# Two-layer transformer-style block with gated mixers and Strassen feed-forward products

A Trainium2 kernel in Tile, and a series of changes to it. Each change is traced through the code, then its result is given.

The kernel streams the projection and feed-forward weights as [128, 4, 512] fp32 tiles through the `raw` and `rawq` pools, and `Weights.cast` splits each into a rounded part and a remainder in `hl`, so that TensorE forms three products per operand pair. `chunk` and `strassen` accumulate into four one-bank tags of `acc`; `strassen` replaces eight block products by seven, whose combined weights are built in four quad tags of `rawq`. `take` hands out the weights in a planned feed order and runs the casts two feeds ahead, while `room` decides when the next load may be issued. ScalarE and VectorE evacuate the banks, apply activations, gates and normalization, and split results for the next projection; `later` and `tick` place that work among the matmuls. Tile orders this through tile dependences, slot releases and the edges that `bank` adds.

## The inputs

The reference program's inputs, by name, type and shape:

~~~text
x: float32 [1, 256, 2048]
ev_w_in: float32 [1, 2048, 3072]
ev_ln_v_g: float32 [1, 1024]
ev_ln_v_b: float32 [1, 1024]
ev_w_s: float32 [1, 8, 128, 128]
ev_b_s: float32 [1, 8, 128]
ev_w_pool: float32 [1, 4, 256, 256]
ev_pool_scale: float32 [1, 1024]
ev_w_out: float32 [1, 2048, 2048]
od_w_in: float32 [1, 2048, 8192]
od_norm_g: float32 [1, 2048]
od_w_out: float32 [1, 2048, 2048]
lb_param: float32 [2, 2048]
ffn_w_up: float32 [2, 2048, 11264]
ffn_conv_w: float32 [2, 3, 11264]
ffn_conv_b: float32 [2, 11264]
ffn_w_down: float32 [2, 5632, 2048]
ln1_g: float32 [2, 2048]
ln1_b: float32 [2, 2048]
ln2_g: float32 [2, 2048]
ln2_b: float32 [2, 2048]
~~~

## The kernel

This version passes the check below.

~~~python
from contextlib import ExitStack
import numpy as np
import concourse.bass as bass
import concourse.tile as tile
from concourse import mybir
from concourse._compat import with_exitstack
F32 = mybir.dt.float32
F32R = mybir.dt.float32r
BF16 = mybir.dt.bfloat16
U8 = mybir.dt.uint8
AF = mybir.ActivationFunctionType
ALU = mybir.AluOpType
AX = mybir.AxisListType
PSUM = bass.MemoryType.PSUM
P = 128
S = 256
D = 2048
DFF = 5632
NF = DFF // P
EPS = 1e-5
ALPHA = float(np.float32(4.0 ** 0.25))
WIN = (2, 4, 8, 16)
SKEW = 3
UNIT = ("P1", "s", "P2", "s", "P3", "o", "P7", "o", "P6", "o", "P5", "o", "P4", "s", "s")
BUFS = 3
class Weights:
    def __init__(self, nc, raw, hl, ahead):
        self.nc, self.raw, self.hl, self.ahead = nc, raw, hl, ahead
        self.feeds, self.loads = [], ([], [])
        self.n_load = [0, 0]
        self.phase = self.open = 0
        self.n_cast = self.n_take = self.n_prep = 0
        self.ring = {}
        self.done = {}
        self.on_pool = set()
    def _load(self, ap, tag):
        r = {"ap": ap, "tag": tag, "last": None, "tile": None, "then": None, "phase": self.phase}
        self.loads[tag != "w"].append(r)
        return r
    def _feed(self, r, uses=(), prep=None):
        n = len(self.feeds)
        for u in (r, *uses):
            u["last"] = n
        self.feeds.append({"r": r, "prep": prep})
    def std(self, aps):
        for ap in aps:
            self._feed(self._load(ap, "w"))
    def quad(self, aps, rest, others=()):
        nc = self.nc
        r12, r11, r22, r21 = (self._load(aps[i], f"q{i}") for i in (3, 0, 2, 1))
        rest, others = iter(rest), iter(others)
        def flat(r):
            return r["tile"].rearrange("p k n -> p (k n)")
        def t3():
            nc.gpsimd.dma_start(flat(r12), flat(r22), accum_op=ALU.add)
        def t2():
            nc.vector.tensor_tensor(out=r11["tile"], in0=r11["tile"], in1=r12["tile"], op=ALU.add)
            nc.gpsimd.dma_start(flat(r21), flat(r11), accum_op=ALU.add)
        def t1():
            nc.vector.tensor_tensor(out=r22["tile"], in0=r11["tile"], in1=r22["tile"], op=ALU.subtract)
        r22["then"] = t3
        products = {"P1": (r11,), "P2": (r21,), "P3": (r22,), "P7": (r12,), "P6": (r11, (r12, r21), t2),
                    "P5": (r22, (r11,), t1), "P4": (r21, (r11,))}
        for f in UNIT:
            if f in products:
                self._feed(*products[f])
            else:
                ap = next(rest if f == "s" else others, None)
                if ap is not None:
                    self.std([ap])
    def load(self, pieces=1, between=None, kind=0):
        r = self.loads[kind][self.n_load[kind]]
        tag = r["tag"]
        r["tile"] = w = self.raw[kind].tile([P, 4, 512], F32, name=f"w{kind}_{self.n_load[kind]}", tag=tag)
        n = 4 // pieces
        for k in range(0, 4, n):
            if between is not None:
                between(k)
            self.nc.sync.dma_start(w[:, k:k + n].rearrange("p k n -> p (k n)"),
                                   r["ap"][:, k * 512:(k + n) * 512])
        if r["then"]:
            r["then"]()
        self.ring.setdefault(tag, []).append(r)
        self.n_load[kind] += 1
    def room(self, kind):
        if kind not in self.raw or self.n_load[kind] == len(self.loads[kind]):
            return False
        r = self.loads[kind][self.n_load[kind]]
        if kind and r["phase"] != self.open:
            return False
        tag = r["tag"]
        ring = self.ring.get(tag, [])
        n = 1 if kind else BUFS
        return len(ring) < n or ring[-n]["last"] < self.n_cast
    def prep(self, upto):
        while self.n_prep < min(len(self.feeds), upto):
            p = self.feeds[self.n_prep]["prep"]
            if p:
                p()
            self.n_prep += 1
    def cast(self, pieces=1, between=None):
        i = self.n_cast
        w = self.feeds[i]["r"]["tile"]
        h = self.hl.tile([P, 4, 512], F32R, name=f"wh{i}", tag="wh")
        l = self.hl.tile([P, 4, 512], F32R, name=f"wl{i}", tag="wl")
        if i in self.on_pool:
            pieces, eng = 4, self.nc.gpsimd
        else:
            eng = self.nc.vector
        n = 4 // pieces
        self.prep(i + 1)
        for k in range(0, 4, n):
            if between is not None:
                between(k)
            sl = slice(k, k + n)
            self.nc.scalar.activation(h[:, sl], w[:, sl], AF.Copy)
            if k == 0:
                self.prep(i + 2)
            eng.tensor_tensor(out=l[:, sl], in0=w[:, sl], in1=h[:, sl].bitcast(F32), op=ALU.subtract)
        self.done[i] = (h, l)
        self.n_cast += 1
    def more(self):
        for kind in (1, 0):
            while self.room(kind):
                self.load(kind=kind)
    def take(self):
        i = self.n_take
        self.more()
        while self.n_cast < min(len(self.feeds), i + 1 + self.ahead):
            self.cast()
            self.more()
        self.n_take += 1
        return self.done.pop(i)
@with_exitstack
def block_kernel(ctx: ExitStack, tc: tile.TileContext, a, out):
    nc = tc.nc
    V, A, G, T = nc.vector, nc.scalar, nc.gpsimd, nc.tensor
    const = ctx.enter_context(tc.tile_pool(name="const", bufs=1))
    resid = ctx.enter_context(tc.tile_pool(name="resid", bufs=1))
    acts = ctx.enter_context(tc.tile_pool(name="acts", bufs=1))
    gbp = ctx.enter_context(tc.tile_pool(name="gbp", bufs=1))
    small = ctx.enter_context(tc.tile_pool(name="small", bufs=2))
    raw = {0: ctx.enter_context(tc.tile_pool(name="raw", bufs=BUFS))}
    hl = ctx.enter_context(tc.tile_pool(name="hl", bufs=3))
    dram = ctx.enter_context(tc.tile_pool(name="dram", bufs=1, space=bass.MemoryType.DRAM))
    acc = ctx.enter_context(tc.tile_pool(name="acc", bufs=1, space=PSUM))
    banks = ["ps0", "ps1", "ps2", "ps3"]
    aux = ctx.enter_context(tc.tile_pool(name="aux", bufs=4, space=PSUM))
    W = Weights(nc, raw, hl, 2)
    for c in (2, 3, 4, 5, 0, 1):
        W.std([a["w_ev_in"][c, g] for g in range(4)])
    for c in range(4):
        W.std([a["w_ev_out"][c, g] for g in (2, 3, 0, 1)])
    def plan_ffn(l):
        W.on_pool |= {len(W.feeds) + i for i in range(2)}
        up, down = a["w_up"][l], a["w_down"][l]
        W.phase += 1
        for p in range(11):
            if p == 0:
                W.std([up[0, g] for g in range(4)])
                W.std([up[11, g] for g in range(4)])
                continue
            now = [down[c, p - 1] for c in range(4 if p < 10 else 2)]
            W.quad([up[p, 0], up[p, 1], up[11 + p, 1], up[11 + p, 0]],
                   [up[p, 2], up[p, 3], up[11 + p, 2], up[11 + p, 3]], now)
        W.std([down[c, 9] for c in (2, 3)])
        W.std([down[c, 10] for c in range(4)])
    plan_ffn(0)
    W.on_pool |= {len(W.feeds) + i for i in range(2)}
    for hg in range(4):
        for c in (4 + hg, hg, 8 + hg, 12 + hg):
            W.std([a["w_od_in"][c, g] for g in range(4)])
    for c in range(4):
        W.std([a["w_od_out"][c, g] for g in range(4)])
    plan_ffn(1)
    cst = const.tile([P, 3, P], F32, name="cst")
    ident, tri, aft = (cst[:, i] for i in range(3))
    mhalf = const.tile([P, 4], F32, name="mhalf")
    G.memset(mhalf, -0.5)
    def new_T(kind, g, pool=acts):
        h = pool.tile([P, 4, S], F32R, name=f"{kind}h{g}", tag=f"{kind}h{g}")
        l = pool.tile([P, 4, S], F32R, name=f"{kind}l{g}", tag=f"{kind}l{g}")
        return h, l
    def split(dst, src, hs, scale=None):
        h, l = dst[0][hs], dst[1][hs]
        if scale is None:
            A.activation(h, src, AF.Copy)
            V.tensor_tensor(out=l, in0=src, in1=h.bitcast(F32), op=ALU.subtract)
        else:
            A.activation(h, src, AF.Copy, scale=scale)
            V.scalar_tensor_tensor(out=l, in0=src, scalar=scale, in1=h.bitcast(F32),
                                   op0=ALU.mult, op1=ALU.subtract)
    XT = [new_T("x", g) for g in range(4)]
    with tc.tile_pool(name="xload", bufs=2) as xl:
        wz = xl.tile([P, 512], BF16, name="wz")
        V.memset(wz, 0.0)
        pz = aux.tile([P, 512], F32, name="pz", tag="aux")
        for _ in range(10):
            T.matmul(pz, wz[:, 0:P], wz, start=True, stop=True)
        xr = [xl.tile([P, 4, S], F32, name="xr", bufs=4) for _ in range(4)]
        def xload(g, ks):
            nc.sync.dma_start(xr[g][:, ks], a["xT"][g].rearrange("p (k s) -> p k s", k=4)[:, ks])
        W.load(4, lambda k: xload(0, np.s_[k:k + 1]))
        for g in range(1, 4):
            xload(g, np.s_[0:4])
            W.load(4)
        W.cast(4, lambda k: split(XT[0], xr[0][:, k], np.s_[:, k]))
        split(XT[1], xr[1], np.s_[:, :, :])
        W.cast(4)
        for g in (2, 3):
            split(XT[g], xr[g], np.s_[:, :, :])
            W.cast(4)
    x_t = [resid.tile([P, D], F32, name=f"x{t}", tag=f"x{t}") for t in range(2)]
    waiting = []
    def later(n, fn):
        waiting.append([n, fn])
    def tick(n=1):
        due = []
        for w in waiting:
            w[0] -= n
        while True:
            due = [w for w in waiting if w[0] <= 0]
            if not due:
                return
            for w in due:
                waiting.remove(w)
                w[1]()
    def chunk(Ts, n, after, head=False, tail=False):
        ps = [acc.tile([P, 512], F32, name="ps", tag=b) for b in banks[:2]]
        banks[:] = banks[2:] + banks[:2]
        def mm(gi, w, t, ks=range(4)):
            h, l = w
            xh, xl_ = Ts[gi]
            ts = slice(t * P, (t + 1) * P)
            for k in ks:
                for i, (s, m) in enumerate(((xh, h), (xh, l), (xl_, h))):
                    T.matmul(ps[t], s[:, k, ts], m[:, k],
                             start=(gi == 0 and k == 0 and i == 0),
                             stop=(gi == n - 1 and k == 3 and i == 2))
        order = list(range(n))
        first = order[:SKEW] if head else []
        last = order[-SKEW:] if tail else []
        ws = [W.take() for _ in first]
        for t in range(2):
            for gi, w in zip(first, ws):
                mm(gi, w, t)
        for gi in order[len(first):n - len(last)]:
            if gi == n - 1:
                tick(9)
            w = W.take()
            for ks in ((0, 1), (2, 3)):
                for t in range(2):
                    mm(gi, w, t, ks)
                tick(0.5)
        if tail:
            tick(9)
        ws = [W.take() for _ in last]
        for t in range(2):
            for gi, w in zip(last, ws):
                mm(gi, w, t)
            after(t, ps[t])
    def combine(Ts, tmp):
        sh = gbp.tile([P, 4, 4, P], F32R, name="sh", tag="g")
        sl = gbp.tile([P, 4, 4, P], F32R, name="sl", tag="b")
        t0, t1 = np.s_[:, :, 0:P], np.s_[:, :, P:S]
        (a21, a11), (s3, o) = ((t[:, :, 0:P], t[:, :, P:S]) for t in (tmp(), tmp()))
        def whole(f, g, ts):
            V.tensor_tensor(out=f, in0=Ts[g][0][ts].bitcast(F32), in1=Ts[g][1][ts].bitcast(F32), op=ALU.add)
        def put(i, f):
            split((sh[:, i], sl[:, i]), f, np.s_[:, :, :])
        whole(a21, 0, t1)
        whole(a11, 0, t0)
        V.tensor_tensor(out=s3, in0=a11, in1=a21, op=ALU.add)
        put(2, s3)
        whole(o, 1, t1)
        V.tensor_tensor(out=a21, in0=a21, in1=o, op=ALU.subtract)
        put(0, a21)
        V.scalar_tensor_tensor(out=a11, in0=a21, scalar=-1.0, in1=a11, op0=ALU.mult, op1=ALU.subtract)
        put(1, a11)
        whole(o, 1, t0)
        V.tensor_tensor(out=o, in0=o, in1=a11, op=ALU.add)
        put(3, o)
        return [(sh[:, i], sl[:, i]) for i in range(4)]
    def strassen(Ts, Ss, tile_of, done, others=()):
        bx, b11, b12, b21 = (acc.tile([P, 512], F32, name="ps", tag=b) for b in banks)
        banks[:] = [banks[i] for i in (1, 3, 0, 2)]
        started = set()
        def mm(bank_, w, sta, ts, end=False):
            for k in range(4):
                for i, (x, m) in enumerate(((sta[0], w[0]), (sta[0], w[1]), (sta[1], w[0]))):
                    T.matmul(bank_, x[:, k, ts], m[:, k], start=(id(bank_) not in started),
                             stop=(end and k == 3 and i == 2), skip_group_check=True)
                    started.add(id(bank_))
                if k == 1:
                    tick(0.25)
            tick(0.25)
        t0, t1, al = slice(0, P), slice(P, S), slice(0, P)
        r = {}
        def snap(name, tag=None):
            r[name] = tile_of(name, tag)
            A.activation(r[name], bx, AF.Copy)
        def p1():
            mm(bx, W.take(), Ts[0], t0, True)
            snap("p1")
        def p2():
            mm(b11, W.take(), Ts[1], t0)
        def p3():
            mm(b12, W.take(), Ss[3], al)
        def p7():
            mm(bx, W.take(), Ss[2], al, True)
            snap("p17", "p17")
            V.tensor_tensor(out=r["p17"], in0=r["p17"], in1=r["p1"], op=ALU.subtract)
            V.tensor_tensor(out=r["p1"], in0=r["p1"], in1=b11, op=ALU.add)
        def p6():
            mm(bx, W.take(), Ss[1], al, True)
            snap("u3")
        def p5():
            mm(bx, W.take(), Ss[0], al, True)
            snap("z")
            V.tensor_tensor(out=r["z"], in0=r["p17"], in1=r["z"], op=ALU.subtract)
        def p4():
            mm(b21, W.take(), Ts[1], t1, True)
            V.tensor_tensor(out=r["u3"], in0=b21, in1=r["u3"], op=ALU.subtract)
            done(0, [r["p1"], r["u3"]])
        def plain(g, c, end):
            w = W.take()
            for b, ts in (((b11, t0), (b21, t1)) if c == 0 else ((b12, t0), (bx, t1))):
                mm(b, w, Ts[g], ts, end and b is not b21)
        products = {"P1": p1, "P2": p2, "P3": p3, "P7": p7, "P6": p6, "P5": p5, "P4": p4}
        groups, others = iter(((2, 0, False), (3, 0, True), (2, 1, False), (3, 1, True))), iter(others)
        n = 0
        for f in UNIT:
            if f in products:
                products[f]()
            elif f == "o":
                fn = next(others, None)
                if fn is not None:
                    fn()
            else:
                n += 1
                if n == 4:
                    tick(9)
                plain(*next(groups))
        V.tensor_tensor(out=r["z"], in0=r["z"], in1=b12, op=ALU.add)
        snap("c22")
        done(1, [r["z"], r["c22"]])
    def bank(mms):
        prev = None
        for i, (o, l, r) in enumerate(mms):
            ins = T.matmul(o, l, r, start=(i == 0), stop=(i == len(mms) - 1))
            if prev is not None:
                tc.add_manual_dep(ins.ins, prev.ins.name,
                                  mybir.DependencyInfo(mybir.DependencyClass.NoSync, mybir.DependencyReason.DATA),
                                  reason="one PSUM bank")
            prev = ins
    def transpose(dst, src):
        T.transpose(dst, src, ident)
    def rsqrt(dst, src, n, scale=None):
        if scale is None:
            V.tensor_scalar(out=dst, in0=src, scalar1=EPS, scalar2=None, op0=ALU.add)
        else:
            V.tensor_scalar(out=dst, in0=src, scalar1=scale, scalar2=EPS, op0=ALU.mult, op1=ALU.add)
        G.tensor_tensor(out=dst, in0=dst, in1=mhalf[:, 0:n], op=ALU.pow)
    def moments(st):
        mv = small.tile([P, 2], F32, name="mv")
        V.bn_aggr(mv, st)
        rs = small.tile([P, 1], F32, name="rs")
        rsqrt(rs, mv[:, 1:2], 1)
        return mv[:, 0:1], rs
    def normalize(dst, src, mean, rs, g, b):
        V.scalar_tensor_tensor(out=dst, in0=src, scalar=mean, in1=g, op0=ALU.subtract, op1=ALU.mult)
        V.scalar_tensor_tensor(out=dst, in0=dst, scalar=rs, in1=b, op0=ALU.mult, op1=ALU.add)
    def transpose_split(dst, src, t):
        pt = aux.tile([P, 4, P], F32, name="pt", tag="aux")
        for k in range(4):
            transpose(pt[:, k], src[:, k * P:(k + 1) * P])
        split(dst, pt, np.s_[:, :, t * P:(t + 1) * P])
    def load_gb(g_ap, b_ap, n=D, eng=G):
        g = gbp.tile([P, D], F32, name="g", tag="g")
        b = gbp.tile([P, D], F32, name="b", tag="b")
        eng.dma_start(g[:, 0:n], g_ap.rearrange("(o n) -> o n", o=1).broadcast_to([P, n]))
        eng.dma_start(b[:, 0:n], b_ap.rearrange("(o n) -> o n", o=1).broadcast_to([P, n]))
        return g, b
    def out_proj(Ts_by_chunk, n, scale_first, g_ap=None, b_ap=None, order=None, final=False):
        last = g_ap is not None
        if last:
            gt, bt = load_gb(g_ap, b_ap)
            sts = [small.tile([P, 4, 6], F32, name=f"st{t}") for t in range(2)]
            new = [new_T("x", g) for g in range(4)] if not final else None
        for c in range(4):
            cs = slice(c * 512, (c + 1) * 512)
            def after(t, ps):
                xs = x_t[t][:, cs]
                if scale_first:
                    V.scalar_tensor_tensor(out=xs, in0=xs, scalar=ALPHA, in1=ps, op0=ALU.mult, op1=ALU.add)
                else:
                    V.tensor_tensor(out=xs, in0=xs, in1=ps, op=ALU.add)
                if not last:
                    return
                V.bn_stats(sts[t][:, c], xs)
                if c < 3:
                    return
                mean, rs = moments(sts[t])
                for q in range(4):
                    qs = slice(q * 512, (q + 1) * 512)
                    normalize(x_t[t][:, qs], x_t[t][:, qs], mean, rs, gt[:, qs], bt[:, qs])
                    if final:
                        nc.sync.dma_start(out[t * P:(t + 1) * P, qs], x_t[t][:, qs])
                    else:
                        transpose_split(new[q], x_t[t][:, qs], t)
            chunk(Ts_by_chunk, n, after, tail=(last and c == 3))
        return new if last else None
    def product(ps, w, sta, t):
        for k in range(4):
            for i, (x, m) in enumerate(((sta[0], w[0]), (sta[0], w[1]), (sta[1], w[0]))):
                T.matmul(ps, x[:, k, t * P:(t + 1) * P], m[:, k], start=(k == 0 and i == 0),
                         stop=(k == 3 and i == 2))
    def add_x(t, c, ps, scale):
        xs = x_t[t][:, c * 512:(c + 1) * 512]
        if scale:
            V.scalar_tensor_tensor(out=xs, in0=xs, scalar=ALPHA, in1=ps, op0=ALU.mult, op1=ALU.add)
        else:
            V.tensor_tensor(out=xs, in0=xs, in1=ps, op=ALU.add)
        return xs
    def down(c, Ts, scale):
        w = W.take()
        for t in range(2):
            ps = aux.tile([P, 512], F32, name="pd", tag="aux")
            product(ps, w, Ts, t)
            tick(0.5)
            add_x(t, c, ps, scale)
    def last_down(Ts, g_ap, b_ap, final):
        gt, bt = load_gb(g_ap, b_ap)
        sts = [small.tile([P, 4, 6], F32, name=f"st{t}") for t in range(2)]
        new = [new_T("x", g) for g in range(4)] if not final else None
        pool_of = {}
        def out_bank(t, c):
            if t == 0 or c == 0:
                b = banks.pop(0)
                banks.append(b)
                return acc.tile([P, 512], F32, name="ps", tag=b)
            return aux.tile([P, 512], F32, name="pd", tag="aux")
        def after(t, c, ps):
            V.bn_stats(sts[t][:, c], add_x(t, c, ps, False))
        def norm(t):
            mean, rs = moments(sts[t])
            for q in range(4):
                qs = slice(q * 512, (q + 1) * 512)
                normalize(x_t[t][:, qs], x_t[t][:, qs], mean, rs, gt[:, qs], bt[:, qs])
                if final:
                    nc.sync.dma_start(out[t * P:(t + 1) * P, qs], x_t[t][:, qs])
                else:
                    transpose_split(new[q], x_t[t][:, qs], t)
        tick(9)
        w = W.take()
        for t in range(2):
            ps = out_bank(t, 0)
            product(ps, w, Ts, t)
            after(t, 0, ps)
        ws = [W.take() for _ in range(3)]
        for t in range(2):
            for c, w in zip((1, 2, 3), ws):
                ps = out_bank(t, c)
                product(ps, w, Ts, t)
                after(t, c, ps)
            norm(t)
        return new
    lb_d = dram.tile([16, P], F32, name="lb_d")
    def lower_bound():
        lp = small.tile([P, 2, 16], F32, name="lp", bufs=1)
        nc.sync.dma_start(lp, a["lbT"].rearrange("p (l h) -> p l h", l=2))
        mx = small.tile([P, 16], F32, name="mx", bufs=1)
        V.tensor_tensor(out=mx, in0=lp[:, 0], in1=lp[:, 1], op=ALU.max)
        for l in range(2):
            V.tensor_tensor(out=lp[:, l], in0=lp[:, l], in1=mx, op=ALU.subtract)
        A.activation(lp, lp, AF.Exp)
        V.tensor_tensor(out=mx, in0=lp[:, 0], in1=lp[:, 1], op=ALU.add)
        V.reciprocal(mx, mx)
        for l in range(2):
            V.tensor_tensor(out=lp[:, l], in0=lp[:, l], in1=mx, op=ALU.mult)
        V.tensor_tensor(out=lp[:, 1], in0=lp[:, 0], in1=lp[:, 1], op=ALU.add)
        V.tensor_tensor(out=lp[:, 1], in0=lp[:, 1], in1=lp[:, 0], op=ALU.subtract)
        def store():
            pl = aux.tile([16, P], F32, name="pl", tag="aux")
            transpose(pl, lp[:, 1])
            row = small.tile([16, P], F32, name="row", bufs=1)
            A.activation(row, pl, AF.Copy)
            nc.sync.dma_start(lb_d, row)
        later(1, store)
    ymix = ExitStack()
    yp = ymix.enter_context(tc.tile_pool(name="ymix0", bufs=1))
    YT = [new_T("y", g, yp) for g in range(4)]
    with tc.tile_pool(name="work0", bufs=1) as wk:
        v_t = [wk.tile([P, 1024], F32, name=f"v{t}") for t in range(2)]
        b_t = [wk.tile([P, 1024], F32, name=f"xb{t}") for t in range(2)]
        ws = wk.tile([P, 8, P], F32, name="ws")
        bs = wk.tile([P, 8], F32, name="bs")
        psc = wk.tile([P, 8], F32, name="psc")
        band = wk.tile([P, 4, 384], F32, name="band")
        def loads0():
            gb = load_gb(a["ln_v_g"], a["ln_v_b"], 1024, nc.sync)
            nc.sync.dma_start(ws, a["w_sT"].rearrange("p (h t) -> p h t", h=8))
            nc.sync.dma_start(bs, a["b_sT"])
            nc.sync.dma_start(psc, a["pool_scT"])
            nc.sync.dma_start(cst, a["cst"][:, 0:384].rearrange("p (k n) -> p k n", k=3))
            nc.sync.dma_start(band, a["cst"][:, 512:2048].rearrange("p (w n) -> p w n", w=4))
            for h in range(8):
                G.affine_select(ws[:, h], ws[:, h], pattern=[[1, P]], compare_op=ALU.is_ge, fill=0.0,
                                base=0, channel_multiplier=-1)
            return gb
        stv = [wk.tile([P, 2, 6], F32, name=f"stv{t}") for t in range(2)]
        def after_v(c):
            def f(t, ps):
                vs = v_t[t][:, c * 512:(c + 1) * 512]
                A.activation(vs, ps, AF.Gelu_apprx_tanh)
                V.bn_stats(stv[t][:, c], vs)
                if c == 1:
                    mean, rs = moments(stv[t])
                    normalize(v_t[t], v_t[t], mean, rs, gv[:, 0:1024], bv[:, 0:1024])
            return f
        def gate(t):
            for q in range(2):
                pg = aux.tile([P, 4, P], F32, name="pg", tag="aux")
                for k in range(4):
                    h = 4 * q + k
                    T.matmul(pg[:, k], ws[:, h], v_t[t][:, h * P:(h + 1) * P], start=True, stop=True)
                for k in range(4):
                    h = 4 * q + k
                    A.activation(v_t[t][:, h * P:(h + 1) * P], pg[:, k], AF.Identity, bias=bs[:, h:h + 1])
        def after_b(c):
            def f(t, ps):
                A.activation(b_t[t][:, c * 512:(c + 1) * 512], ps, AF.Copy)
            return f
        def pool(gi):
            wp = wk.tile([P, 2, S], F32, name="wp", bufs=2)
            G.dma_start(wp, a["w_pool"][gi].rearrange("(k p) n -> p k n", p=P))
            pT = wk.tile([P, 2, S], F32, name="pT", tag="u", bufs=2)
            pp = aux.tile([P, 2, S], F32, name="pp", tag="aux")
            mms = []
            for k in range(2):
                cs = slice(gi * S + k * P, gi * S + (k + 1) * P)
                mms += [(pp[:, k], b_t[0][:, cs], band[:, gi, 0:S]),
                        (pp[:, k, P:S], b_t[1][:, cs], band[:, gi, S:384])]
            bank(mms)
            A.activation(pT, pp, AF.Copy)
            py = aux.tile([P, 2, S], F32, name="py", tag="aux")
            bank([(py[:, d], wp[:, k, d * P:(d + 1) * P], pT[:, k]) for d in range(2) for k in range(2)])
            for d in range(2):
                kb = (gi % 2) * 2 + d
                split(YT[2 + gi // 2], py[:, d], np.s_[:, kb, :], scale=psc[:, gi * 2 + d:gi * 2 + d + 1])
        def after_u(c):
            def f(t, ps):
                u = wk.tile([P, 512], F32, name="u", bufs=2)
                A.activation(u, ps, AF.Gelu_apprx_tanh)
                V.tensor_tensor(out=u, in0=u, in1=v_t[t][:, c * 512:(c + 1) * 512], op=ALU.mult)
                later(1, lambda: transpose_split(YT[c], u, t))
            return f
        chunk(XT, 4, after_v(0))
        gv, bv = loads0()
        chunk(XT, 4, after_v(1))
        lower_bound()
        for t in range(2):
            nc.sync.dma_start(x_t[t], a["x"][t * P:(t + 1) * P])
        chunk(XT, 4, after_b(0))
        later(1, lambda: gate(0))
        later(2, lambda: gate(1))
        chunk(XT, 4, after_b(1))
        for gi in range(4):
            later(1 + gi, lambda gi=gi: pool(gi))
        chunk(XT, 4, after_u(0))
        chunk(XT, 4, after_u(1))
        XT = out_proj([YT[g] for g in (2, 3, 0, 1)], 4, True, a["ln1_g"][0], a["ln1_b"][0])
    ymix.close()
    def ffn(l, XT, final):
        with ExitStack() as pools:
            wk = pools.enter_context(tc.tile_pool(name=f"workf{l}", bufs=1))
            raw[1] = pools.enter_context(tc.tile_pool(name=f"rawq{l}", bufs=1))
            W.open += 1
            cw = wk.tile([P, 4, 2 * NF], F32, name="cw")
            G.dma_start(cw, a["conv"][l].rearrange("p (j n) -> p j n", j=4))
            def h_tile(name="h", tag=None):
                return wk.tile([P, 512], F32, name=name, tag=tag or "h", bufs=1 if tag else 4)
            GT = {}
            def post(p, part, hs, hc):
                o = wk.tile([P, 4, S], F32, name="hc", tag="hc", bufs=2)
                hc[part] = o
                if part == 1:
                    GT[p] = tuple(wk.tile([P, 4, S], F32R, name=f"y{i}", tag=f"y{i}", bufs=2) for i in "hl")
                for kk in range(2):
                    pt = aux.tile([P, 2, S], F32, name="ph", tag="aux")
                    for k in range(2):
                        for tt in range(2):
                            fs = slice((2 * kk + k) * P, (2 * kk + k + 1) * P)
                            transpose(pt[:, k, tt * P:(tt + 1) * P], hs[tt][:, fs])
                    two = np.s_[:, 2 * kk:2 * kk + 2]
                    for k in range(2):
                        blk = part * NF + p * 4 + 2 * kk + k
                        ob = o[:, 2 * kk + k]
                        A.activation(ob, pt[:, k], AF.Identity, scale=cw[:, 2, blk:blk + 1],
                                     bias=cw[:, 3, blk:blk + 1])
                        for s, w in ((2, 0), (1, 1)):
                            V.scalar_tensor_tensor(
                                out=ob[:, s:S], in0=pt[:, k, 0:S - s], scalar=cw[:, w, blk:blk + 1],
                                in1=ob[:, s:S], op0=ALU.mult, op1=ALU.add)
                    if part == 0:
                        A.activation(o[two], o[two], AF.Silu)
                    else:
                        V.tensor_tensor(out=o[two], in0=o[two], in1=hc[0][two], op=ALU.mult)
                        split(GT[p], o[two], two)
            def ready(p):
                hc = {}
                return lambda part, hs: later(0.5 if part and p == 10 else 1, lambda: post(p, part, hs, hc))
            def conv(part, done):
                hs = [h_tile() for _ in range(2)]
                def f(t, ps):
                    A.activation(hs[t], ps, AF.Copy)
                    if t == 1:
                        done(part, hs)
                return f
            done = ready(0)
            chunk(XT, 4, conv(0, done), head=True)
            XS = combine(XT, lambda: wk.tile([P, 4, S], F32, name="cmb", tag="hc", bufs=2))
            chunk(XT, 4, conv(1, done))
            for p in range(1, 11):
                downs = [lambda c=c, p=p: down(c, GT[p - 1], p == 1) for c in range(4)]
                strassen(XT, XS, h_tile, ready(p), downs[:4 if p < 10 else 2])
            for fn in downs[2:]:
                fn()
            XT = last_down(GT[10], a["ln2_g"][l], a["ln2_b"][l], final)
            del raw[1]
        return XT
    XT = ffn(0, XT, False)
    yp = ymix.enter_context(tc.tile_pool(name="ymix1", bufs=1))
    YT = [new_T("y", g, yp) for g in range(4)]
    with tc.tile_pool(name="work1", bufs=1) as wk:
        lb = gbp.tile([P, D], F32, name="lb", tag="g")
        omlb = gbp.tile([P, D], F32, name="omlb", tag="b")
        G.dma_start(lb, lb_d.rearrange("(o h) p -> o (h p)", o=1).broadcast_to([P, D]))
        V.tensor_scalar(out=omlb, in0=lb, scalar1=-1.0, scalar2=1.0, op0=ALU.mult, op1=ALU.add)
        tri_r = wk.tile([P, P], F32R, name="tri_r")
        A.activation(tri_r, tri, AF.Copy)
        aft_r = wk.tile([P, P], F32R, name="aft_r")
        A.activation(aft_r, aft, AF.Copy)
        msk = wk.tile([P, 4, P], U8, name="msk")
        for k in range(4):
            V.tensor_copy(msk[:, k], tri)
        att = [wk.tile([P, 4, P], F32, name=f"att{t}") for t in range(2)]
        for t in range(2):
            G.memset(att[t], 0.0)
        heads = [slice(k * P, (k + 1) * P) for k in range(4)]
        lo, hi = slice(0, 64), slice(64, P)
        def heads4(hg):
            qs = slice(hg * 512, (hg + 1) * 512)
            ng = wk.tile([P, 512], F32, name="ng", bufs=1)
            G.dma_start(ng, a["norm_g"][qs].rearrange("(o n) -> o n", o=1).broadcast_to([P, 512]))
            eb, kd, ke, kx, qd, qx, vv, o_s, st = {}, {}, {}, {}, {}, {}, {}, {}, {}
            def after_f(t, ps):
                f = wk.tile([P, 512], F32, name="f", tag="ta", bufs=2)
                kh = wk.tile([P, 512], F32, name="kh", tag="tb", bufs=2)
                A.activation(f, ps, AF.Sigmoid)
                V.tensor_tensor(out=f, in0=f, in1=omlb[:, qs], op=ALU.mult)
                V.tensor_tensor(out=f, in0=f, in1=lb[:, qs], op=ALU.add)
                V.tensor_scalar(out=kh, in0=f, scalar1=-1.0, scalar2=1.0, op0=ALU.mult, op1=ALU.add)
                A.activation(f, f, AF.Ln)
                fh = wk.tile([P, 512], F32R, name="fh", tag="fh", bufs=1)
                fl = wk.tile([P, 512], F32R, name="fl", tag="fl", bufs=1)
                split((fh, fl), f, np.s_[:, :])
                later(1.5 + t, lambda: gates(t, fh, fl, kh))
            def gates(t, fh, fl, kh):
                pb = aux.tile([P, 4, P], F32, name="pb", tag="aux")
                bank([(pb[:, k], w[:, hs], tri_r) for k, hs in enumerate(heads) for w in (fh, fl)])
                eb[t] = wk.tile([P, 4, P], F32, name="eb", tag="eb", bufs=2)
                kd[t] = wk.tile([P, 4, P], F32, name="kd", tag="kd", bufs=2)
                kx[t] = wk.tile([P, 4, 64], F32, name="kx", tag="kx", bufs=2)
                end = small.tile([P, 4, 1], F32, name="end")
                V.tensor_copy(end, pb[:, :, 63:64])
                A.activation(eb[t], pb, AF.Exp)
                A.activation(kd[t], pb, AF.Exp, scale=-1.0)
                for k in range(4):
                    A.activation(kx[t][:, k], pb[:, k, lo], AF.Exp, scale=-1.0, bias=end[:, k])
                if t == 0:
                    pe = aux.tile([P, 512], F32, name="pe", tag="aux")
                    bank([(pe, aft_r, w) for w in (fh, fl)])
                    ke[0] = wk.tile([P, 512], F32, name="ke", tag="ke", bufs=1)
                    A.activation(ke[0], pe, AF.Exp)
                    V.tensor_tensor(out=ke[0], in0=ke[0], in1=kh, op=ALU.mult)
                pk = aux.tile([P, 4, P], F32, name="pk", tag="aux")
                for k in range(4):
                    transpose(pk[:, k], kh[:, heads[k]])
                V.tensor_tensor(out=kd[t], in0=pk, in1=kd[t], op=ALU.mult)
                V.tensor_tensor(out=kx[t], in0=pk[:, :, lo], in1=kx[t], op=ALU.mult)
            def after_q(t, ps):
                q = wk.tile([P, 512], F32, name="q", tag="ta", bufs=2)
                A.activation(q, ps, AF.Sigmoid)
                V.tensor_tensor(out=q, in0=q, in1=ps, op=ALU.mult)
                later(1 + t / 2, lambda: queries(t, q))
            def queries(t, q):
                pq = aux.tile([P, 4, P], F32, name="pq", tag="aux")
                for k in range(4):
                    transpose(pq[:, k], q[:, heads[k]])
                if t == 1:
                    dec = small.tile([P, 4, 1], F32, name="dec")
                    V.tensor_copy(dec, eb[1][:, :, 63:64])
                qd[t] = eb[t]
                V.tensor_tensor(out=qd[t], in0=pq, in1=eb[t], op=ALU.mult)
                if t == 1:
                    qx[1] = wk.tile([P, 4, P], F32, name="qx", tag="fh", bufs=1)
                    V.tensor_copy(qx[1][:, :, lo], qd[1][:, :, lo])
                    for k in range(4):
                        V.tensor_scalar(out=qx[1][:, k, hi], in0=qd[1][:, k, hi], scalar1=dec[:, k],
                                        scalar2=None, op0=ALU.mult)
                later(1, lambda: scores(t))
            def scores(t):
                pa = aux.tile([P, 4, P], F32, name="pa", tag="aux")
                for k in range(4):
                    T.matmul(pa[:, k], kd[t][:, k], qd[t][:, k], start=True, stop=True)
                V.copy_predicated(att[t], msk, pa)
                px = aux.tile([64, 4, 64], F32, name="px", tag="aux")
                for k in range(4):
                    T.matmul(px[:, k], kx[t][:, k], qd[t][:, k, hi], start=True, stop=True)
                A.activation(att[t][lo, :, hi], px, AF.Copy)
            def after_i(t, ps):
                vv[t] = wk.tile([P, 512], F32, name="vv", tag="vv", bufs=2)
                A.activation(vv[t], ps, AF.Copy)
                if t == 0:
                    later(0.5, state)
                later(1 + t, lambda: outputs(t))
            def state():
                pu = aux.tile([P, 4, P], F32, name="pu", tag="aux")
                for k, hs in enumerate(heads):
                    T.matmul(pu[:, k], ke[0][:, hs], vv[0][:, hs], start=True, stop=True)
                st[0] = wk.tile([P, 4, P], F32, name="st", tag="fl", bufs=1)
                A.activation(st[0], pu, AF.Copy)
            def outputs(t):
                po = aux.tile([P, 512], F32, name="po", tag="aux")
                mms = [(po[:, hs], att[t][:, k], vv[t][:, hs]) for k, hs in enumerate(heads)]
                if t == 1:
                    mms += [(po[:, hs], qx[1][:, k], st[0][:, k]) for k, hs in enumerate(heads)]
                bank(mms)
                o = wk.tile([P, 512], F32, name="o", tag="ta", bufs=2)
                A.activation(o, po, AF.Copy)
                sq = wk.tile([P, 4, P], F32, name="sq", tag="vv", bufs=2)
                A.activation(sq, o.rearrange("p (k n) -> p k n", k=4), AF.Square)
                ss = small.tile([P, 4], F32, name="ss")
                V.tensor_reduce(ss, sq, axis=AX.X, op=ALU.add)
                rsqrt(ss, ss, 4, scale=1.0 / P)
                for k, hs in enumerate(heads):
                    V.scalar_tensor_tensor(out=o[:, hs], in0=o[:, hs], scalar=ss[:, k:k + 1], in1=ng[:, hs],
                                           op0=ALU.mult, op1=ALU.mult)
                o_s[t] = o
            def after_g(t, ps):
                g = wk.tile([P, 512], F32, name="gg", tag="tb", bufs=2)
                A.activation(g, ps, AF.Sigmoid)
                V.tensor_tensor(out=o_s[t], in0=o_s[t], in1=g, op=ALU.mult)
                later(1, lambda: transpose_split(YT[hg], o_s[t], t))
            chunk(XT, 4, after_f, head=(hg == 0))
            chunk(XT, 4, after_q)
            chunk(XT, 4, after_i)
            chunk(XT, 4, after_g)
        for hg in range(4):
            heads4(hg)
        XT = out_proj(YT, 4, True, a["ln1_g"][1], a["ln1_b"][1])
    ymix.close()
    ffn(1, XT, True)
def _constants():
    c = np.zeros((P, 2048), np.float32)
    s = np.arange(P)[:, None]
    t = np.arange(P)[None, :]
    same = (s // 64) == (t // 64)
    c[:, 0:128] = s == t
    c[:, 128:256] = same & (s <= t)
    c[:, 256:384] = s > t
    pos = np.arange(1, S + 1)
    rows = np.arange(S)[:, None]
    cols = np.arange(S)[None, :]
    for i, w in enumerate(WIN):
        full = ((rows <= cols) & (rows > cols - w)) / np.minimum(pos, w)[None, :].astype(np.float32)
        full = full.astype(np.float32) - (rows == cols).astype(np.float32)
        o = 512 + i * 384
        c[:, o:o + 256] = full[0:P]
        c[:, o + 256:o + 384] = full[P:, P:]
    return c
def _tiles(w):
    lead = w.shape[:-2]
    k, n = w.shape[-2:]
    w = w.reshape(lead + (k // 512, 4, P, n // 512, 512))
    m = len(lead)
    w = np.transpose(w, tuple(range(m)) + (m + 3, m, m + 2, m + 1, m + 4))
    return np.ascontiguousarray(w).reshape(lead + (n // 512, k // 512, P, 2048))
def _layout(i):
    f = {k: np.asarray(v) for k, v in i.items()}
    x = f["x"].reshape(S, D)
    conv = np.concatenate([f["ffn_conv_w"], f["ffn_conv_b"][:, None]], axis=1)
    conv = conv.reshape(2, 4, 2 * NF, P).transpose(0, 3, 1, 2).reshape(2, P, 8 * NF)
    r = {
        "x": x,
        "xT": x.T.reshape(4, 4, P, S).transpose(0, 2, 1, 3).reshape(4, P, 4 * S),
        "cst": _constants(),
        "w_ev_in": _tiles(f["ev_w_in"][0]),
        "w_ev_out": _tiles(f["ev_w_out"][0]),
        "w_od_in": _tiles(f["od_w_in"][0]),
        "w_od_out": _tiles(f["od_w_out"][0]),
        "w_up": _tiles(f["ffn_w_up"]),
        "w_down": _tiles(f["ffn_w_down"]),
        "ln_v_g": f["ev_ln_v_g"][0],
        "ln_v_b": f["ev_ln_v_b"][0],
        "w_sT": f["ev_w_s"][0].transpose(2, 0, 1).reshape(P, 1024),
        "b_sT": f["ev_b_s"][0].T,
        "w_pool": f["ev_w_pool"][0],
        "pool_scT": f["ev_pool_scale"][0].reshape(8, P).T,
        "norm_g": f["od_norm_g"][0],
        "lbT": f["lb_param"].reshape(2, 16, P).transpose(2, 0, 1).reshape(P, 32),
        "conv": conv,
        "ln1_g": f["ln1_g"], "ln1_b": f["ln1_b"], "ln2_g": f["ln2_g"], "ln2_b": f["ln2_b"],
    }
    return {k: np.ascontiguousarray(v) for k, v in r.items()}
def kernel(**inputs):
    import concourse.bacc as _bacc
    from concourse.bass_utils import run_bass_kernel_spmd as _run
    nc = _bacc.Bacc("TRN2", target_bir_lowering=False, num_devices=1)
    arrays, args = {}, {}
    for name, v in _layout(inputs).items():
        arrays[f"in_{name}"] = v
        args[name] = nc.dram_tensor(f"in_{name}", v.shape, mybir.dt.from_np(v.dtype), kind="ExternalInput").ap()
    o = nc.dram_tensor("out_0", (S, D), F32, kind="ExternalOutput").ap()
    with tile.TileContext(nc) as tc:
        block_kernel(tc, args, o)
    r = _run(nc, [arrays], core_ids=[0])
    return r.results[0]["out_0"].reshape(1, S, D)
~~~

## The check

Each version is built for the chip and then run in the instruction-level simulator with its race detector on. The run must end, and the outputs must be finite and agree with the reference within bounds. A version can fail by a data race (a PSUM bank conflict among them), a semaphore race, a deadlock, NaN or inf, wrong values, a read of memory that it has not written, or a refusal by the build. The simulator fills memory that was never written with NaN and refuses most reads of bytes that still belong to an earlier tile. Tile gives a tile its slot at its first write; tiles of one tag take their slots in the order in which the code first writes them, while other ready work may be reordered; a deadlock over slots is found when the kernel is built.

## Change 1, to the kernel above

~~~diff
--- before.py
+++ after.py
@@ -23,6 +23,8 @@
 SKEW = 3
 UNIT = ("P1", "s", "P2", "s", "P3", "o", "P7", "o", "P6", "o", "P5", "o", "P4", "s", "s")
 BUFS = 3
+EDGE = 252
+STAGGER = ((0, 32, 64, 96, 128, 160, 192, 256), (0, 224, 288, 320, 352, 384, 416, 448))
 class Weights:
     def __init__(self, nc, raw, hl, ahead):
         self.nc, self.raw, self.hl, self.ahead = nc, raw, hl, ahead
@@ -136,10 +138,11 @@
     nc = tc.nc
     V, A, G, T = nc.vector, nc.scalar, nc.gpsimd, nc.tensor
     const = ctx.enter_context(tc.tile_pool(name="const", bufs=1))
+    small = ctx.enter_context(tc.tile_pool(name="small", bufs=2))
+    edge = ctx.enter_context(tc.tile_pool(name="edge", bufs=1))
     resid = ctx.enter_context(tc.tile_pool(name="resid", bufs=1))
     acts = ctx.enter_context(tc.tile_pool(name="acts", bufs=1))
     gbp = ctx.enter_context(tc.tile_pool(name="gbp", bufs=1))
-    small = ctx.enter_context(tc.tile_pool(name="small", bufs=2))
     raw = {0: ctx.enter_context(tc.tile_pool(name="raw", bufs=BUFS))}
     hl = ctx.enter_context(tc.tile_pool(name="hl", bufs=3))
     dram = ctx.enter_context(tc.tile_pool(name="dram", bufs=1, space=bass.MemoryType.DRAM))
@@ -173,6 +176,7 @@
     for c in range(4):
         W.std([a["w_od_out"][c, g] for g in range(4)])
     plan_ffn(1)
+    edge.tile([P, EDGE], F32, name="edge")
     cst = const.tile([P, 3, P], F32, name="cst")
     ident, tri, aft = (cst[:, i] for i in range(3))
     mhalf = const.tile([P, 4], F32, name="mhalf")
@@ -181,6 +185,14 @@
         h = pool.tile([P, 4, S], F32R, name=f"{kind}h{g}", tag=f"{kind}h{g}")
         l = pool.tile([P, 4, S], F32R, name=f"{kind}l{g}", tag=f"{kind}l{g}")
         return h, l
+    def staggered(pool, at):
+        tiles, end = [], 0
+        for i in range(8):
+            if at[i] > end:
+                pool.tile([P, (at[i] - end) // 4], F32, name=f"pad{i}")
+                end = at[i]
+            tiles.append(pool.tile([P, 4, S], F32R, name=f"y{'hl'[i % 2]}{i // 2}"))
+        return [(tiles[2 * g], tiles[2 * g + 1]) for g in range(4)]
     def split(dst, src, hs, scale=None):
         h, l = dst[0][hs], dst[1][hs]
         if scale is None:
@@ -489,7 +501,7 @@
         later(1, store)
     ymix = ExitStack()
     yp = ymix.enter_context(tc.tile_pool(name="ymix0", bufs=1))
-    YT = [new_T("y", g, yp) for g in range(4)]
+    YT = staggered(yp, STAGGER[0])
     with tc.tile_pool(name="work0", bufs=1) as wk:
         v_t = [wk.tile([P, 1024], F32, name=f"v{t}") for t in range(2)]
         b_t = [wk.tile([P, 1024], F32, name=f"xb{t}") for t in range(2)]
~~~

The change opens `small` earlier, adds an `edge` pool with one tile that nothing writes, and allocates the first `YT` through `staggered`, with unwritten pads between tiles. Two things are to be checked: whether the pools open together fit in an SBUF partition in every phase, including `ffn`, and whether `staggered` returns eight tiles with separate slots, paired as `split` and `chunk` expect.

The pools open throughout take, per partition, 1,568 B in `const`, 16,384 in `resid`, 32,768 in `acts`, 16,384 in `gbp`, 1,408 in `small`, 24,576 in `raw` and 49,152 in `hl`. The `edge` tile's 252 × 4 = 1,008 B round to 1,024, which makes 143,264. The Trainium skill's page "SBUF — State Buffer" leaves about 224 − 16 KiB, so a phase has about 69,500 B. `ymix0` with 256 B of pads and `work0` take 68,032, `workf` and `rawq` 68,992, `ymix1` and `work1` 69,120. Each phase fits, and `edge`, having no write, never asks for a slot.

`STAGGER[0]` holds running pad totals: six pads of 32 B and one of 64. The name `f"y{'hl'[i % 2]}{i // 2}"` runs from yh0 to yl3, eight names and so eight one-slot tags. `(tiles[2 * g], tiles[2 * g + 1])` is high part, then low part. `split` writes `dst[0]` and `dst[1]` in that order, and `chunk` unpacks `xh, xl_ = Ts[gi]` likewise. The pads are neither written nor read, so no unwritten byte reaches an engine.

Verdict: it passes the check.

Result: the version passed the check.

## Change 2, to the kernel above

~~~diff
--- before.py
+++ after.py
@@ -28,13 +28,12 @@
         self.nc, self.raw, self.hl, self.ahead = nc, raw, hl, ahead
         self.feeds, self.loads = [], ([], [])
         self.n_load = [0, 0]
-        self.phase = self.open = 0
         self.n_cast = self.n_take = self.n_prep = 0
         self.ring = {}
         self.done = {}
         self.on_pool = set()
     def _load(self, ap, tag):
-        r = {"ap": ap, "tag": tag, "last": None, "tile": None, "then": None, "phase": self.phase}
+        r = {"ap": ap, "tag": tag, "last": None, "tile": None, "then": None}
         self.loads[tag != "w"].append(r)
         return r
     def _feed(self, r, uses=(), prep=None):
@@ -85,10 +84,7 @@
     def room(self, kind):
         if kind not in self.raw or self.n_load[kind] == len(self.loads[kind]):
             return False
-        r = self.loads[kind][self.n_load[kind]]
-        if kind and r["phase"] != self.open:
-            return False
-        tag = r["tag"]
+        tag = self.loads[kind][self.n_load[kind]]["tag"]
         ring = self.ring.get(tag, [])
         n = 1 if kind else BUFS
         return len(ring) < n or ring[-n]["last"] < self.n_cast
@@ -154,7 +150,6 @@
     def plan_ffn(l):
         W.on_pool |= {len(W.feeds) + i for i in range(2)}
         up, down = a["w_up"][l], a["w_down"][l]
-        W.phase += 1
         for p in range(11):
             if p == 0:
                 W.std([up[0, g] for g in range(4)])
@@ -575,7 +570,6 @@
         with ExitStack() as pools:
             wk = pools.enter_context(tc.tile_pool(name=f"workf{l}", bufs=1))
             raw[1] = pools.enter_context(tc.tile_pool(name=f"rawq{l}", bufs=1))
-            W.open += 1
             cw = wk.tile([P, 4, 2 * NF], F32, name="cw")
             G.dma_start(cw, a["conv"][l].rearrange("p (j n) -> p j n", j=4))
             def h_tile(name="h", tag=None):
~~~

The change removes the `phase` and `open` counters, so `room` admits a quad load whenever `raw[1]` exists and the tag's ring allows it. Two things are to be checked: whether each quad tile comes from a pool that stays open until its last read in `cast` or `prep`, and whether the ring test alone holds back a reload until the slot's earlier tile has been used.

`rawq0` has four one-slot tags of 8,192 B, and the `ExitStack` in `ffn(0, XT, False)` closes it on return. The quad load list runs on into the second layer, whose first quad is cast between `P1` at feed 290 and `P4` at feed 302, long after that close.

The ring test is `ring[-n]["last"] < self.n_cast` with n = 1. The first layer's last quad has its last uses at feeds 191 to 193, and the `take` of feed 191 brings `n_cast` to 194. The earlier uses are issued, but four second-layer tiles now fill `rawq0`.

Stacked in opening order, `rawq0` spans bytes 36,224 to 68,992 of the phase area and `work1` 32,768 to 69,120. The "ta" slots of `f` lie on the quad and wait for its release. Without `A.activation(f, ps, AF.Sigmoid)` the first projection keeps its two one-slot banks; the second projection takes the other two; the third cannot start. Its feeds 210 to 212 hold all three `wh` slots, feed 213 waits, and feed 290, which would begin freeing the quad, stands behind it. The circle is closed.

Verdict: it deadlocks.

Result: the version deadlocked.

~~~text
DeadlockException: Deadlock detected!
Tile g_9705 (needed by I-9707, InstDMACopy from kernel.py::376) is waiting for a slot of tag 'g' (without tag= or offset=, a tile's tag is its name) of pool 'gbp' (bufs=1); all of that tag's slots are held by lb_6938.
Tile b_9706 (needed by I-9708, InstDMACopy from kernel.py::377) is waiting for a slot of tag 'b' (without tag= or offset=, a tile's tag is its name) of pool 'gbp' (bufs=1); all of that tag's slots are held by omlb_6939.
Tile ps_7289 (needed by I-7297, InstMatmult from kernel.py::232) is waiting for a slot of tag 'ps2' of pool 'acc' (bufs=1); all of that tag's slots are held by ps_6957.
Tile ps_7290 (needed by I-7303, InstMatmult from kernel.py::232) is waiting for a slot of tag 'ps1' of pool 'acc' (bufs=1); all of that tag's slots are held by ps_6958.
[cut]
~~~

## Change 3, to the kernel above

~~~diff
--- before.py
+++ after.py
@@ -85,10 +85,7 @@
     def room(self, kind):
         if kind not in self.raw or self.n_load[kind] == len(self.loads[kind]):
             return False
-        r = self.loads[kind][self.n_load[kind]]
-        if kind and r["phase"] != self.open:
-            return False
-        tag = r["tag"]
+        tag = self.loads[kind][self.n_load[kind]]["tag"]
         ring = self.ring.get(tag, [])
         n = 1 if kind else BUFS
         return len(ring) < n or ring[-n]["last"] < self.n_cast
~~~

The change drops the comparison of a quad load's `phase` with `self.open` from `room`, leaving both counters in place but no longer compared. Two things are to be checked: whether `ring[-n]["last"] < self.n_cast` by itself keeps a quad slot until its earlier readers are issued, and whether every quad tile that `ffn(1, XT, True)` reads was allocated in a pool still open then.

`cast` raises `n_cast` only after emitting its reads, and `last` is the highest feed that uses a tile. For the last quad of `ffn(0, XT, False)` it is 191 for q3, 192 for q2, and 193 for q0 and q1. The test is false until those feeds are cast, so a slot's earlier readers are issued before a reload, and this place holds.

By the `take` of feed 191, which raises `n_cast` to 194, the test has come true for all four tags. Quad loads 40 to 43 belong to the second layer, yet `self.raw[kind]` is still `rawq0`. They fill its 32,768 B, `del raw[1]` follows and the pool closes, while the feeds that cast them are 290 to 302 of `ffn(1, XT, True)`.

Beside those bytes about 37,800 remain, but `ymix1` and `work1` need 69,120, so `work1`, stacked after `ymix1`, lies on the quad. `f` in `after_f` gets no bytes, so its Sigmoid cannot empty the first projection's two banks. The third projection needs these banks; its feeds 210 to 212 keep the three `wh` slots, and feed 213 waits. Feed 290 follows 213 in tag order, so the quad is never released.

Verdict: it deadlocks.

Result: the version deadlocked.

~~~text
DeadlockException: Deadlock detected!
Tile g_9705 (needed by I-9707, InstDMACopy from kernel.py::378) is waiting for a slot of tag 'g' (without tag= or offset=, a tile's tag is its name) of pool 'gbp' (bufs=1); all of that tag's slots are held by lb_6938.
Tile b_9706 (needed by I-9708, InstDMACopy from kernel.py::379) is waiting for a slot of tag 'b' (without tag= or offset=, a tile's tag is its name) of pool 'gbp' (bufs=1); all of that tag's slots are held by omlb_6939.
Tile ps_7289 (needed by I-7297, InstMatmult from kernel.py::234) is waiting for a slot of tag 'ps2' of pool 'acc' (bufs=1); all of that tag's slots are held by ps_6957.
Tile ps_7290 (needed by I-7303, InstMatmult from kernel.py::234) is waiting for a slot of tag 'ps1' of pool 'acc' (bufs=1); all of that tag's slots are held by ps_6958.
[cut]
~~~
